# A change to a kernel

A Trainium2 kernel in Tile. Each change is traced through the code before it is run; then its result is given, and at the end why.

## The inputs

From the reference program:

~~~python
D_MODEL = 2048
BATCH = 1
SEQ = 256
DEPTH = 1
DEC_BATCH = 1
DEC_SEQ = 32
PAST_LEN = 512
CHUNK = 64
D_POOL = 1024
POOL_WINDOWS = (2, 4, 8, 16)
N_POOL_GROUPS = 4
POOL_GROUP = D_POOL // N_POOL_GROUPS
POOL_HIST = max(POOL_WINDOWS) - 1
D_SSD = 2048
SSD_HEAD_DIM = 64
SSD_HEADS = D_SSD // SSD_HEAD_DIM
SSD_GROUPS = 2
HEADS_PER_GROUP = SSD_HEADS // SSD_GROUPS
D_STATE = 128
SSD_CONV = 4
CONV_DIM = D_SSD + 2 * SSD_GROUPS * D_STATE
D_MIX = D_POOL + D_SSD
D_IN_PROJ = D_POOL + D_SSD + CONV_DIM + SSD_HEADS
D_FF = 5632
FFN_CONV = 3
EPS = 1e-6
kernel_name = "pool_ssd_hybrid_streaming_step"
_drawn_inputs = setup_inputs
def setup_inputs(seed: int = 0) -> dict:
    key = jax.random.key(seed)
    ks = jax.random.split(key, 32)
    f32 = jnp.float32
    nrm = lambda k, shape, sc: jax.random.normal(k, shape, f32) * sc
    gain = lambda k, shape: 1.0 + 0.1 * jax.random.normal(k, shape, f32)
    dt0 = jnp.exp(jax.random.uniform(ks[10], (DEPTH, SSD_HEADS), f32, np.log(1e-3), np.log(1e-1)))
    return {
        "x_prompt": nrm(ks[0], (BATCH, SEQ, D_MODEL), 1.0),
        "x_sample": nrm(ks[1], (DEC_BATCH, DEC_SEQ, D_MODEL), 1.0),
        "cache_pool": nrm(ks[2], (DEPTH, DEC_BATCH, POOL_HIST, D_POOL), 1.0),
        "state_ssd_conv": nrm(ks[3], (DEPTH, DEC_BATCH, SSD_CONV - 1, CONV_DIM), 1.0),
        "state_ssd": nrm(ks[4], (DEPTH, DEC_BATCH, SSD_HEADS, SSD_HEAD_DIM, D_STATE), 0.1),
        "state_ffn_conv": nrm(ks[5], (DEPTH, DEC_BATCH, FFN_CONV - 1, 2 * D_FF), 1.0),
        "norm_mix_pre": gain(ks[6], (DEPTH, D_MODEL)),
        "w_in": nrm(ks[7], (DEPTH, D_MODEL, D_IN_PROJ), D_MODEL ** -0.5),
        "w_pool": nrm(ks[8], (DEPTH, N_POOL_GROUPS, POOL_GROUP, POOL_GROUP), POOL_GROUP ** -0.5),
        "pool_scale": gain(ks[9], (DEPTH, D_POOL)),
        "ssd_conv_w": nrm(ks[11], (DEPTH, SSD_CONV, CONV_DIM), SSD_CONV ** -0.5),
        "ssd_conv_b": nrm(ks[12], (DEPTH, CONV_DIM), 0.02),
        "ssd_dt_bias": dt0 + jnp.log(-jnp.expm1(-dt0)),
        "ssd_a_log": jnp.log(jax.random.uniform(ks[13], (DEPTH, SSD_HEADS), f32, 1.0, 16.0)),
        "ssd_d": gain(ks[14], (DEPTH, SSD_HEADS)),
        "ssd_norm": gain(ks[15], (DEPTH, D_SSD)),
        "w_out": nrm(ks[16], (DEPTH, D_MIX, D_MODEL), D_MIX ** -0.5),
        "norm_mix_post": gain(ks[17], (DEPTH, D_MODEL)),
        "norm_ffn_pre": gain(ks[18], (DEPTH, D_MODEL)),
        "w_up": nrm(ks[19], (DEPTH, D_MODEL, 2 * D_FF), D_MODEL ** -0.5),
        "ffn_conv_w": nrm(ks[20], (DEPTH, FFN_CONV, 2 * D_FF), FFN_CONV ** -0.5),
        "ffn_conv_b": nrm(ks[21], (DEPTH, 2 * D_FF), 0.02),
        "w_down": nrm(ks[22], (DEPTH, D_FF, D_MODEL), D_FF ** -0.5),
        "norm_ffn_post": gain(ks[23], (DEPTH, D_MODEL)),
    }
def setup_inputs(seed=0):
    import zlib
    import numpy as np
    out = dict(_drawn_inputs(seed))
    spreads = {}
    factors = {'ffn_conv_b': 3.462}
    for name, (base, spread) in spreads.items():
        noise = np.random.default_rng([zlib.crc32(name.encode()), seed]).standard_normal(out[name].shape)
        drawn = base * np.exp(spread * noise) if base else spread * noise
        out[name] = __import__('jax').numpy.asarray(drawn.astype(out[name].dtype))
    for name, factor in factors.items():
        out[name] = (out[name] * factor).astype(out[name].dtype)
    return out
~~~

## The kernel

This version passes the check below. Parts that the changes do not touch are left out, as marked.

~~~python
from contextlib import ExitStack
import concourse.bass as bass
import concourse.tile as tile
from concourse import mybir
from concourse._compat import with_exitstack
from concourse.masks import make_identity
F32 = mybir.dt.float32
F32R = mybir.dt.float32r
AF = mybir.ActivationFunctionType
ALU = mybir.AluOpType
AX = mybir.AxisListType
PSUM = bass.MemoryType.PSUM
DRAM = bass.MemoryType.DRAM
P = 128
TC = {"schedule_with_timeline_sim": True}
D_MODEL = 2048
NP_ = 256
NS = 32
NT = NP_ + NS
D_POOL = 1024
D_SSD = 2048
CONV = 2560
HEADS = 32
D_FF = 5632
EPS = 1e-6
KD = D_MODEL // P
NX = D_SSD // P
NF = D_FF // P
NXC = CONV // P
NU = D_POOL // P
BLK = ((0, P), (P, P), (NP_, NS))
WINDOWS = (2, 4, 8, 16)
HALF = NF // 2
MW = 416
EVAC = 100
SUMS_AFTER = 2
XS_RATE = (0, 0, 1, 0, 1, 0, 1, 0)
Z_RATE = (1, 0, 1, 1, 0, 1, 1, 0)
TAIL = NT - P
NB = 768
NW = NB + HEADS
CHUNKS = ((0, 1), (1, 1), (2, 1), (3, 1), (4, 1), (5, 1), (6, 2), (8, 2), (10, 2), (12, 2), (14, 2))
BUSY = 11
TURNED = 6
PIECES = ((6, 4), (10, 6))
# ... lines 46 to 83 left out
):
    nc = tc.nc
    act, dve, pool, pe, sp = nc.scalar, nc.vector, nc.gpsimd, nc.tensor, nc.sync
    def rows(ap):
        return ap.rearrange("o (t p) -> (o t) p", p=P)
    def rows3(ap):
        return ap.rearrange("o r (t p) -> (o r t) p", p=P)
    def rows4(ap):
        return ap.rearrange("o b r (t p) -> (o b r t) p", p=P)
    const = ctx.enter_context(tc.tile_pool(name="const", bufs=1))
    wpool = ctx.enter_context(tc.tile_pool(name="wpool", bufs=4))
    apool = ctx.enter_context(tc.tile_pool(name="apool", bufs=16))
    bpool = ctx.enter_context(tc.tile_pool(name="bpool", bufs=20))
    acc_ps = ctx.enter_context(tc.tile_pool(name="acc_ps", bufs=5, space=PSUM))
    aux_ps = ctx.enter_context(tc.tile_pool(name="aux_ps", bufs=3, space=PSUM))
    dram = ctx.enter_context(tc.tile_pool(name="dram", bufs=1, space=DRAM))
    def aux(shape, name):
        return aux_ps.tile(shape, F32, tag="aux", name=name)
    def atile(name):
        return apool.tile([P, 2, NT], F32R, tag="a", name=name)
    def btile(name):
        return bpool.tile([P, NT], F32, tag="b", name=name)
    def split_from(a, src, scale=None):
        if scale is None:
            act.activation(a[:, 0, :], src, AF.Copy)
            dve.tensor_tensor(a[:, 1, :], src, a[:, 0, :].bitcast(F32), op=ALU.subtract)
        else:
            return (
                act.activation(a[:, 0, :], src, AF.Copy, scale=scale),
                dve.scalar_tensor_tensor(
                    a[:, 1, :], src, scale, a[:, 0, :].bitcast(F32), op0=ALU.mult, op1=ALU.subtract
                ),
            )
    ahead = [0]
    pin = tc.keep_in_program_order
    def fetch_w(view, kb, nk, c0, nc_):
        raw = wpool.tile([P, nk, nc_], F32, tag="raw", name="raw")
        with tc.high_priority(offset=ahead[0]):
            if view is win:
                for k0, k1, src in ((0, TURNED, win0),) + tuple((k, k + n, w) for (k, n), w in zip(PIECES, view)):
                    a, b = max(k0, kb), min(k1, kb + nk)
                    if a < b:
                        sp.dma_start(out=raw[:, a - kb : b - kb, :], in_=src[:, a - k0 : b - k0, c0 : c0 + nc_])
            else:
                sp.dma_start(out=raw, in_=view[:, kb : kb + nk, c0 : c0 + nc_])
        return raw
    def split_w(raw, kb, nk, nc_, after=()):
        out = []
        step = min(nk, 1024 // nc_)
        for k in range(0, nk, step):
            n = min(step, nk - k)
            hi = wpool.tile([P, n, nc_], F32R, tag="hi", name="whi")
            lo = wpool.tile([P, n, nc_], F32R, tag="lo", name="wlo")
# ... lines 137 to 143 left out
        return out
    def mm3(out, wh, wl, a, start, stop, then=lambda ins: ins):
        then(pe.matmul(out, wh, a[:, 0, :], start=start, stop=False))
        then(pe.matmul(out, wh, a[:, 1, :], start=False, stop=False))
        then(pe.matmul(out, wl, a[:, 0, :], start=False, stop=stop))
    def project(view, groups, acts, ksplit, before=None, done=None, spare=(), hold=(), behind=None, wait=()):
        n_all = sum(-(-w // P) for _, w in groups)
        accs = [acc_ps.tile([P, NT], F32, tag="acc", name="acc") for m in range(n_all - len(spare))]
        accs.extend(spare)
        k_first, k_last = ksplit[0][0], ksplit[-1][0] + ksplit[-1][1] - 1
        after = before(*ksplit[0]) if before else None
# ... lines 155 to 175 left out
    def blocks_out(d, t, src, pool_):
        s = pool_.tile([P, NT], F32, tag="blocks", bufs=1, name="blocks")
        dve.transpose(s, src)
        dv = d[:, t * P : (t + 1) * P].rearrange("(j r) (i f) -> i r j f", r=32, f=32)
        for i in range(4):
            sp.dma_start(out=dv[i], in_=s[32 * i : 32 * (i + 1), :].rearrange("r (j f) -> r j f", f=32))
    K16 = [(0, 8), (8, 8)]
    ones = const.tile([P, P], F32, name="ones")
    pool.memset(ones, 1.0)
    upool = ExitStack()
    up_ = upool.enter_context(tc.tile_pool(name="upool", bufs=1))
    start = ExitStack()
    xin = start.enter_context(tc.tile_pool(name="xin", bufs=1))
    busy = xin.tile([P, NT], F32R, name="busy")
    for o, n in BLK:
        pin(dve.tensor_copy(busy[:, o : o + n], ones[:, 0:n]))
    ident = const.tile([P, P], F32, name="ident")
    make_identity(nc, ident)
    x0 = [wpool.tile([P, TURNED * P], F32, tag="hi", name="x0") for b in range(2)]
    x0s = wpool.tile([NS, TURNED * P], F32, tag="lo", name="x0s")
    xt = xin.tile([P, 9, NS * (KD - TURNED)], F32, name="xt")
    win = [w_in[0, k * P : (k + n) * P, :].rearrange("(p j) w -> p j w", p=P) for k, n in PIECES]
    win0 = w_in[0, 0 : TURNED * P, :].rearrange("(k p) w -> p k w", p=P)
    O_Z, O_X = D_POOL, D_POOL + D_SSD
    O_B, O_DT = O_X + D_SSD, O_X + CONV
    raws = []
    def first_input(queue, b, c):
        pin(queue.dma_start(out=x0[b][:, c], in_=x_prompt[0, b * P : (b + 1) * P, c]))
    def columns_of(c):
        k, n = PIECES[c]
        return slice(NS * (k - TURNED), NS * (k - TURNED + n))
    def input_load(c):
        k, n = PIECES[c]
        f = slice(k * P, (k + n) * P)
        for i in range(4):
            pool.dma_start(
                out=xt[NS * i : NS * (i + 1), 0:8, columns_of(c)],
                in_=x_prompt[0, :, f].rearrange("(b t) (i w) -> i t b w", t=NS, i=4)[i],
            )
        for i in range(4):
            pool.dma_start(
                out=xt[NS * i : NS * (i + 1), 8, columns_of(c)], in_=x_sample[0, :, f].rearrange("t (i w) -> i t w", i=4)[i]
            )
    def piece(kb):
        c = int(kb >= PIECES[1][0])
        return c, kb - PIECES[c][0]
    def first_load(kb, n):
        raw = wpool.tile([P, n, NW], F32, tag="raw", name="raw")
        if kb < TURNED:
            src = win0[:, kb : kb + n]
        else:
            c, j = piece(kb)
            src = win[c][:, j : j + n]
        pin(sp.dma_start(out=raw[:, :, 2 * P :], in_=src[:, :, O_B : O_B + NW - 2 * P]))
        pin(sp.dma_start(out=raw[:, :, : 2 * P], in_=src[:, :, D_POOL - 2 * P : D_POOL]))
        raws.append(raw)
    g_mix_pre = const.tile([P, KD], F32, name="g0")
    g_in = xin.tile([TURNED, P], F32, name="g_in")
    pin(act.dma_start(out=g_in, in_=norm_mix_pre[0, 0 : TURNED * P].rearrange("(k p) -> k p", p=P)))
    for b in range(2):
        first_input(sp, b, slice(0, 2 * P))
    pin(act.dma_start(out=x0s, in_=x_sample[0, :, 0 : TURNED * P]))
# ... lines 238 to 243 left out
    tri = const.tile([P, P], F32, name="tri")
# ... lines 245 to 247 left out
    eps_t = const.tile([P, 1], F32, name="eps_t")
    pool.memset(eps_t, EPS)
    warm = const.tile([P, 1], F32, name="warm")
    pin(act.activation(warm, eps_t, AF.Copy))
    rec = const.tile([P, 16], F32, name="rec")
    for t in range(16):
        pool.memset(rec[:, t : t + 1], 1.0 / (t + 1))
    scan_one = const.tile([HEADS, NT], F32, name="scan_one")
# ... lines 256 to 258 left out
    sel = const.tile([HEADS, 2], F32, name="sel")
    pick = const.tile([HEADS, NX], F32, name="pick")
# ... lines 261 to 263 left out
    sel64 = const.tile([HEADS, 2, 64], F32, name="sel64")
    dve.tensor_copy(sel64, sel.unsqueeze(2).broadcast_to([HEADS, 2, 64]))
    NE = 4
    ebuf = []
    for i in range(NE):
        e = const.tile([P, 326], F32, name=f"ebuf{i}")
# ... lines 270 to 276 left out
    for i in range(4):
        e = up_.tile([P, 350], F32, name=f"ubuf{i}")
        pool.memset(e, 0.0)
        ubuf.append(e)
    pb_in = xin.tile([108, P], F32, name="pb_in")
# ... lines 282 to 285 left out
    pa_in = xin.tile([124, P], F32, name="pa_in")
# ... lines 287 to 292 left out
    pc_in = xin.tile([120, P], F32, name="pc_in")
    pool.dma_start(out=pc_in, in_=rows4(cache_pool))
    pf_in = xin.tile([NF * 2, 6, P], F32, name="pf_in")
# ... lines 296 to 300 left out
    hp = const.tile([HEADS, 3], F32, name="hp")
    for i, v in enumerate((ssd_dt_bias, ssd_a_log, ssd_d)):
        pool.dma_start(out=hp[:, i : i + 1], in_=v.rearrange("o h -> h o"))
    def columns(src, n, name, copy=None):
        o = const.tile([P, n], F32, name=name)
        p_ = aux([P, n], "pt")
        pin(pe.transpose(p_, src, ident[:n, :n]))
        if copy is None:
            pin(dve.tensor_copy(o, p_))
        else:
            copy.append((o, p_))
        return o
    xn = []
    xT = []
    xT_d = dram.tile([D_MODEL, NT], F32, name="xT_d")
    first = [aux([P, NT], "acc_x") for _ in range(2)]
    first += [acc_ps.tile([P, NT], F32, tag="acc", name="acc") for _ in range(5)]
    def keep_busy(n):
        for _ in range(n):
            pin(pe.matmul(first[1], busy[:, 0:P], busy, start=True, stop=True))
# ... lines 321 to 323 left out
    ssum = xin.tile([P, 12], F32, name="ssum")
    junk = wpool.tile([P, TURNED * P], F32, tag="lo", name="junk")
    sel4 = xin.tile([P, NS], F32, name="sel4")
    dve.tensor_reduce(sel4, ident.rearrange("p (i t) -> p t i", i=4), axis=AX.X, op=ALU.add)
    spots = xin.tile([P, 9, NS], F32, name="spots")
    pf = const.tile([P, 6, NF * 2], F32, name="pf")
# ... lines 330 to 332 left out
    def turn_first(t):
        p_ = aux([P, NT], "pt")
        for b in range(2):
            pin(pe.transpose(p_[:, b * P : (b + 1) * P], x0[b][:, t * P : (t + 1) * P], ident))
            keep_busy(0 if t else 2)
        pin(pe.transpose(p_[:, NP_:], x0s[:, t * P : (t + 1) * P], ident[:NS, :NS]))
        return p_
    def prepare(i, p_=None):
        kb, n = CHUNKS[i]
        raw = raws.pop(0)
        w = xin.tile([P, n, 2 * NW + HEADS], F32R, tag="w", bufs=3, name="w")
        hi, lo = w[:, :, :NW], w[:, :, NW : 2 * NW]
        tiles = range(kb, kb + n)
# ... lines 346 to 389 left out
    SQUARES = {7: range(3), 8: range(3, 6), 9: range(6, 9)}
    early = ExitStack()
    early.enter_context(tc.high_priority(offset=2000))
    p_ = turn_first(0)
    keep_busy(3)
    ahead_w = [prepare(0, p_)]
    for i, (kb, n) in enumerate(CHUNKS):
        if TURNED <= i + 1 < len(CHUNKS):
            ahead_w.append(prepare(i + 1))
        if i == len(CHUNKS) - 1:
# ... lines 400 to 412 left out
            rstd = const.tile([P, NT], F32, tag="spread", bufs=3, name="rstd")
# ... lines 414 to 450 left out
    pah = const.tile([P, 100], F32, name="pah")
    act.activation(pah, pa[:, 0:100], AF.Copy, scale=0.5)
    p_scale = pa[:, 100:108]
    g_ssd = const.tile([P, NX], F32, name="g_ssd")
# ... lines 455 to 457 left out
    mp = mixer.enter_context(tc.tile_pool(name="mixer", bufs=1))
    sc_stage = const.tile([P, 2, 3, NXC], F32, name="sc_stage")
    np_stage = const.tile([P, 2, 15, NU], F32, name="np_stage")
# ... lines 461 to 465 left out
    def conv_in(i, p_):
        e = ebuf[n_conv[0] % NE]
        n_conv[0] += 1
        with tc.high_priority(offset=EVAC):
            dve.tensor_tensor(e[:, 3:259], p_[:, :NP_], rstd[:, :NP_], op=ALU.mult)
            dve.tensor_tensor(e[:, 262:294], p_[:, NP_:], rstd[:, NP_:], op=ALU.mult)
        pool.tensor_copy(e[:, 259:262], hist_c[:, :, i])
        return e
    def conv_out(i, e, out):
# ... lines 475 to 477 left out
        c = mp.tile([P, 291], F32, tag="conv", bufs=2, name="conv")
# ... lines 479 to 483 left out
        th = mp.tile([P, 291], F32, tag="tanh", bufs=2, name="tanh")
# ... lines 485 to 489 left out
    def pool_in(i, p_):
        u = u_of[i] = ubuf[n_u[0] % 4]
        n_u[0] += 1
        with tc.high_priority(offset=EVAC):
            dve.tensor_tensor(u[:, 15:271], p_[:, :NP_], rstd[:, :NP_], op=ALU.mult)
            dve.tensor_tensor(u[:, 286:318], p_[:, NP_:], rstd[:, NP_:], op=ALU.mult)
        pool.tensor_copy(u[:, 271:286], hist_u[:, :, i])
# ... lines 497 to 511 left out
    v = mp.tile([HEADS, NT], F32, tag="z", bufs=4, name="v")
    v_lo = mp.tile([HEADS, NT], F32, tag="sq", bufs=2, name="v_lo")
# ... lines 514 to 518 left out
    for i in range(2):
        pool_in(NU - 2 + i, first[i])
    xs_ps = [project(win, [(O_X, 256)], xn, K16, wait=last_split)]
    for t in range(KD):
        if t < TURNED:
# ... lines 524 to 528 left out
        pin(sp.dma_start(out=to, in_=xT[t]))
    xs_in = {}
    def htile(name, n=NT, tag=None):
        return mp.tile([HEADS, n], F32, tag=tag or name, name=name, bufs={"z": 4}.get(tag, 2) if tag else 1)
# ... lines 533 to 556 left out
    g = mp.tile([HEADS, 4, MW], F32, tag="m", bufs=2, name="g")[:, 0, :]
# ... lines 558 to 566 left out
    g_d = dram.tile([HEADS, MW], F32, name="g_d")
    sp.dma_start(out=g_d, in_=g)
# ... lines 569 to 572 left out
    tok = mp.tile([P, 3, 2, HEADS], F32, name="tok")
    tokd = const.tile([P, 3, HEADS], F32, name="tokd")
    for b, (o, go) in enumerate(((0, 0), (P, 256), (TAIL, MW - P))):
        p_ = aux([P, 3, HEADS], "ptok")
# ... lines 577 to 586 left out
    p_ = aux([P, 2 * NX], "phv")
    pe.matmul(p_, sel64.rearrange("h r q -> h (r q)"), hv, start=True, stop=True)
    dcol = const.tile([P, 2 * NX], F32, name="dcol")
# ... lines 590 to 595 left out
    b_d = dram.tile([NT, 2 * P], F32, name="b_d")
    cbt = mp.tile([P, 2, MW], F32, name="cbt")
    pool.memset(cbt, 0.0)
    for gi in range(2):
        blocks_out(b_d, gi, bc[gi], mp)
        p_ = aux([P, MW], "pcb")
# ... lines 602 to 609 left out
    h0v = state_ssd.rearrange("o b (t r) q n -> (r q) (o b t) n", r=2)
    hpv = new_ssd_p.rearrange("o b (t r) q n -> (r q) (o b t) n", r=2)
    hsv = new_ssd_s.rearrange("o b (t r) q n -> (r q) (o b t) n", r=2)
    xs = []
    ready = []
    def ssd_first(q):
        gb = mp.tile([P, 4, MW], F32, tag="gb", bufs=2, name="gb")
        pool.dma_start(out=gb, in_=g_d[4 * q : 4 * q + 4, :].unsqueeze(0).broadcast_to([P, 4, MW]))
        h0 = mp.tile([P, 2 * P], F32, tag="h0", bufs=2, name="h0")
# ... lines 619 to 623 left out
        h0t = mp.tile([P, 2, P], F32, tag="h0t", bufs=2, name="h0t")
        dve.transpose(h0t.rearrange("p i c -> p (i c)"), h0)
        ce = mp.tile([P, 4, NS], F32, tag="ce", bufs=2, name="ce")
        act.activation(ce, gb[:, :, 384:], AF.Exp)
        cs = bc[2 + q // 4][:, NP_:]
        dve.tensor_tensor(ce, ce, cs.unsqueeze(1).broadcast_to([P, 4, NS]), op=ALU.mult)
        ready.append((gb, h0t, ce))
    tokens = {}
    def ssd_tokens(q):
        xk = mp.tile([P, 3, 2 * P], F32, tag="xk", bufs=2, name="xk")
        c = slice(2 * q * P, (2 * q + 2) * P)
        pool.dma_start(out=xk[:, 0:2, :], in_=xs_d[:NP_, c].rearrange("(b p) c -> p b c", p=P))
        pool.dma_start(out=xk[:, 2, :], in_=xs_d[TAIL:, c])
        tokens[q] = xk
    def ssd_quad(q):
        gi = q // 4
# ... lines 640 to 643 left out
        xw = mp.tile([P, 3, 2 * P], F32, tag="xw", bufs=2, name="xw")
# ... lines 645 to 648 left out
        m = mp.tile([P, 4, MW], F32, tag="m", bufs=2, name="m")
# ... lines 650 to 678 left out
        for i in range(2):
            t = 2 * q + i
            dve.scalar_tensor_tensor(xs[t], xs[t], dcol[:, t : t + 1], ys[i], op0=ALU.mult, op1=ALU.add)
    def token_sums(p_, sq, first_, last_, pin=False):
        for b, o in enumerate((0, P, NT - P)):
            ins = pe.matmul(
                p_[:, b : b + 1], sq[:, o : o + P], ones[:, 0:1],
                start=first_ and b == 0, stop=last_ and b == 2, skip_group_check=True,
            )
            if pin:
                tc.keep_in_program_order(ins)
    def token_rstd(p_, scale, name):
        o = const.tile([P, 3], F32, tag="trs", bufs=2, name=name)
        act.activation(o, p_[:, 0:3], AF.Sqrt, bias=eps_t, scale=scale)
        dve.reciprocal(o, o)
        return o
    sums_at = []
    def spread(rs, name, pin=False, out=None):
        p_ = aux([P, NT], name) if out is None else out
        for b, (o, n) in enumerate(BLK):
            ins = pe.matmul(
                p_[:, o : o + n], rs[:, b : b + 1].broadcast_to([P, P]), ident[:, P - n :], start=True, stop=True
            )
            if pin:
                tc.keep_in_program_order(ins)
        return p_
    def rstd_all(sq, scale, name, pin=False):
        p_ = aux([P, NT], "psum_t")
        ins = pe.matmul(p_, ones, sq, start=True, stop=True)
        if pin:
            tc.keep_in_program_order(ins)
            sums_at.append(ins)
        with tc.high_priority(offset=800 if pin else 0):
            o = const.tile([P, NT], F32, tag="spread", bufs=3, name=name)
            act.activation(o, p_, AF.Sqrt, bias=eps_t, scale=scale)
            dve.reciprocal(o, o)
        return o
    def copy_out(p_, pool_, name):
        o = pool_.tile([P, NT], F32, tag="spread", bufs=3, name=name)
        act.activation(o, p_, AF.Copy)
        return o
    def sq_add(accum, src, pool_, first_):
        if first_:
            act.activation(accum, src, AF.Square)
        else:
            q = pool_.tile([P, NT], F32, tag="sq", bufs=2, name="sq")
            act.activation(q, src, AF.Square)
            pool.tensor_tensor(accum, accum, q, op=ALU.add)
    gsum = [mp.tile([P, NT], F32, tag="gsum", bufs=2, name="gsum") for _ in range(2)]
    zs = {}
    def gate_in(t, p_):
        z = mp.tile([P, NT], F32, tag="z", bufs=4, name="z")
        with tc.high_priority(offset=EVAC):
            dve.tensor_tensor(z, p_, rstd, op=ALU.mult)
        zs[t] = z
    def gate_silu(t):
        th = mp.tile([P, NT], F32, tag="tanh", bufs=2, name="tanh_z")
        act.activation(th, zs[t], AF.Tanh, scale=0.5)
        dve.scalar_tensor_tensor(zs[t], th, 1.0, zs[t], op0=ALU.add, op1=ALU.mult)
    def gate_mul(t):
        dve.tensor_tensor(xs[t], xs[t], zs[t], op=ALU.mult)
        sq_add(gsum[t // 8], xs[t], mp, t % 8 == 0)
    def xs_evac(i, ps):
        for j in range(2):
            xs_in[2 * i + j] = conv_in(2 * i + j, ps[j])
    def xs_conv(i):
        for j in range(2):
            o = btile("xs")
            conv_out(2 * i + j, xs_in[2 * i + j], o)
            blocks_out(xs_d, 2 * i + j, o, mp)
            xs.append(o)
    xs_d = dram.tile([NT, D_SSD], F32, name="xs_d")
    xs_evac(0, xs_ps[0])
    quads = list(range(NX // 2))
    gates = list(range(NX))
    done = [-1]
    rg = []
    def run_quads(n):
        for _ in range(n):
            if quads and 2 * quads[0] + 1 < len(xs):
                done[0] = 2 * quads[0] + 1
                ssd_quad(quads.pop(0))
    def run_gates():
        while gates and gates[0] in zs and gates[0] <= done[0]:
            gate_mul(gates.pop(0))
    for i in range(1, NX // 2):
        if XS_RATE[i]:
            ssd_tokens(quads[0])
        ps = project(win, [(O_X + 256 * i, 256)], xn, K16)
        xs_evac(i, ps)
        xs_conv(i - 1)
        run_quads(XS_RATE[i])
    for i in range(NX // 2):
        if Z_RATE[i]:
            ssd_tokens(quads[0])
        ps = project(win, [(O_Z + 256 * i, 256)], xn, K16)
        for j in range(2):
            gate_in(2 * i + j, ps[j])
        if i == 0:
            xs_conv(NX // 2 - 1)
        if i == 5:
            rg.append(rstd_all(gsum[0], 0.25 / 1024, "rg0"))
# ... lines 781 to 785 left out
        if i > 5:
            for t in range(4 * i - 24, 4 * i - 20):
                dve.tensor_tensor(xs[t], xs[t], rg[0], op=ALU.mult)
    run_quads(NX)
    run_gates()
    for i in (NU - 2, NU - 1):
        rows_ = mp.tile([P, 4, MW], F32, tag="m", bufs=2, name="win_m")
        u, cur = u_of[i], pool_window(i, (rows_[:, j, :318] for j in range(4)))
        for c in (slice(15, 271), slice(286, 318)):
            dve.scalar_tensor_tensor(
                u[:, c], cur[:, c], 1.0 / WINDOWS[i // 2], u[:, c], op0=ALU.mult, op1=ALU.subtract
            )
    assert not gates and not quads
    def state_out(stage, n, outs, pool_):
        for s in range(2):
            p_ = aux([n, P], "pso")
            pe.transpose(p_, stage[:, s, :], ident)
            o = pool_.tile([P, P], F32, tag="so", bufs=2, name="so")
            act.activation(o[:n, :], p_, AF.Copy)
            sp.dma_start(out=outs[s], in_=o[:n, :])
    ups = [project(win, [(512, 256)], xn, K16)]
    rg.append(rstd_all(gsum[1], 0.25 / 1024, "rg1"))
    mixer.close()
    outp = ExitStack()
    op_ = outp.enter_context(tc.tile_pool(name="outp", bufs=1))
    uin = {}
    mix = [None] * (NU + NX)
    def pool_tile(i):
        u = u_of[i]
        cur = pool_window(i, (op_.tile([P, 318], F32, tag="win", bufs=3, name="win") for _ in range(4)))
        w = WINDOWS[i // 2]
        d = op_.tile([P, NT], F32, tag="dpool", bufs=2, name="dpool")
        dve.scalar_tensor_tensor(d[:, :NP_], cur[:, 15:271], 1.0 / w, u[:, 15:271], op0=ALU.mult, op1=ALU.subtract)
        dve.scalar_tensor_tensor(d[:, NP_:], cur[:, 286:318], 1.0 / w, u[:, 286:318], op0=ALU.mult, op1=ALU.subtract)
        a = op_.tile([P, 2, NT], F32R, tag="du", bufs=4, name="du")
        split_from(a, d)
        uin[i] = a
    def pool_parts(i):
        a = op_.tile([P, 2, NT], F32R, tag="du", bufs=4, name="du")
        for o, n, c in ((0, NP_, 15), (NP_, NS, 286)):
            src = u_of[i][:, c : c + n]
            act.activation(a[:, 0, o : o + n], src, AF.Copy)
            dve.tensor_tensor(a[:, 1, o : o + n], src, a[:, 0, o : o + n].bitcast(F32), op=ALU.subtract)
        uin[i] = a
    wpv = w_pool.rearrange("o g (k p) c -> p (o g k) c", p=P)
    def pool_group(i):
        raw = fetch_w(wpv, 2 * i, 2, 0, 256)
        wq = split_w(raw, 0, 2, 256)[0]
        for j in range(2):
            o = aux([P, NT], "acc_x") if j else acc_ps.tile([P, NT], F32, tag="acc", name="acc")
            c = slice(j * P, (j + 1) * P)
            for k, hi, lo in wq:
                mm3(o, hi[:, c], lo[:, c], uin[2 * i + k], k == 0, k == 1)
            a = op_.tile([P, 2, NT], F32R, name=f"mixp{2 * i + j}")
            split_from(a, o, p_scale[:, 2 * i + j : 2 * i + j + 1])
            mix[2 * i + j] = a
    for n, i in enumerate((2, 1, 0)):
        ps = ups.pop() if n == 0 else project(win, [(256 * i, 256)], xn, K16)
        for j in range(2):
            pool_in(2 * i + j, ps[j])
        if n:
            pool_group(i + 2)
        for t in range(2 * i + 2, 2 * i + 4):
            if n:
                pool_tile(t)
            else:
                pool_parts(t)
        for t in range(8 + 3 * n, min(11 + 3 * n, NX)):
            tc.keep_in_program_order(dve.tensor_tensor(xs[t], xs[t], rg[1], op=ALU.mult))
    for t in range(NX):
        a = atile("mixs")
        split_from(a, xs[t], g_ssd[:, t : t + 1])
        mix[NU + t] = a
# ... lines 859 to 862 left out
    xT = op_.tile([P, KD, NT], F32, name="xT2")
    x1 = []
    msum = op_.tile([P, NT], F32, name="msum")
    p_m = aux([P, NT], "psum_m")
    tc.keep_in_program_order(act.activation(warm, eps_t, AF.Sqrt))
    last_sq = []
    def mix_out(p_):
        m = len(x1)
        o = btile("mg")
        if m < KD - 2:
            sq_add(msum, p_, op_, m == 0)
        else:
            q = op_.tile([P, NT], F32, name=f"msq{m}")
            with tc.high_priority(offset=400):
                act.activation(q, p_, AF.Square)
            last_sq.append(q)
        if m == KD - 1:
            for i, q in enumerate(last_sq):
                if i:
                    state_mm(LATE, *late_in[0], pin=True)
                tc.keep_in_program_order(pe.matmul(p_m, ones, q, start=False, stop=i == 1))
        act.activation(o, p_, AF.Copy, scale=g_mix_post[:, m : m + 1])
        x1.append(o)
    btok = op_.tile([P, 2, 3, P], F32, name="btok")
    for gi in range(2):
        c = slice(gi * P, (gi + 1) * P)
        sp.dma_start(out=btok[:, gi, 0:2, :], in_=b_d[:NP_, c].rearrange("(b p) c -> p b c", p=P))
        pool.memset(btok[: P - NS, gi, 2, :], 0.0)
        sp.dma_start(out=btok[P - NS :, gi, 2, :], in_=b_d[NP_:, c])
    def state_in(t, spare=False, ahead_=False):
        if spare:
            xw, a = btile("xw_p"), btile("xw_s")
            xp, xq, h = xw[:, : 2 * P], a[:, :P], a[:, P : 2 * P]
        else:
            a = atile("xw_a") if ahead_ else op_.tile([P, 2, NT], F32R, tag="du", bufs=4, name="xw")
            a = a.rearrange("p r c -> p (r c)").bitcast(F32)
            xp, xq, h = a[:, : 2 * P], a[:, 2 * P : 3 * P], a[:, 3 * P : 4 * P]
        c = slice(t * P, (t + 1) * P)
        w = tokd[:, :, 2 * t : 2 * t + 2]
        pool.dma_start(out=xp.rearrange("p (b c) -> p b c", b=2), in_=xs_d[:NP_, c].rearrange("(b p) c -> p b c", p=P))
        pool.dma_start(out=xq, in_=xs_d[TAIL:, c])
        pool.dma_start(out=h, in_=h0v[:, t, :])
        for x_, w_, n in ((xp, w[:, 0:2, :], 2), (xq, w[:, 2:3, :], 1)) if spare else ((a[:, : 3 * P], w, 3),):
            o = x_.rearrange("p (b r q) -> p b r q", b=n, r=2)
            dve.tensor_tensor(o, o, w_.unsqueeze(3).broadcast_to([P, n, 2, 64]), op=ALU.mult)
        dve.tensor_scalar(h, h, dcol[:, NX + t : NX + t + 1], None, op0=ALU.mult)
        return xp, xq, h
    def state_mm(t, xp, xq, h, pin=False):
        gi = t // 8
        st = acc_ps.tile([P, 2, P], F32, tag="acc", name="pst")
        for o, x_, b in ((0, xp[:, :P], 0), (0, xp[:, P:], 1), (1, xq, 2)):
            ins = pe.matmul(st[:, o, :], x_, btok[:, gi, b, :], start=b != 1, stop=b != 0)
            if pin:
                tc.keep_in_program_order(ins)
        ho = (
            op_.tile([P, 2 * NT], F32, tag=f"mixp{t - LATE}", bufs=1, name="ho")
            if pin else op_.tile([P, 318], F32, tag="win", bufs=3, name="ho")
        )[:, : 2 * P].rearrange("p (r c) -> p r c", r=2)
        act.activation(ho, st, AF.Copy)
        pool.tensor_tensor(ho[:, 1, :], ho[:, 1, :], h, op=ALU.add)
        sp.dma_start(out=hpv[:, t, :], in_=ho[:, 0, :])
        sp.dma_start(out=hsv[:, t, :], in_=ho[:, 1, :])
    LATE = NX - 8
    late_in = []
    def mix_before(g):
        def hook(kb, n):
            if g == 0 and kb == 0:
                pool_group(1)
                pool_group(0)
            if g == 7 and kb == 0:
                pe.matmul(p_m, ones, msum, start=True, stop=False)
        return hook
    for grp in ((0, 1), (2,), (3,), (4,), (5,), (6,), (7,)):
        project(
            wov, [(256 * c, 256) for c in grp], mix, [(8, 8), (16, 8), (0, 8)],
            mix_before(grp[0]), lambda m, p_: mix_out(p_),
        )
        if grp[0] < 6:
            for t in range(LATE * (grp[0] - 2) // 4, LATE * (grp[0] - 1) // 4) if grp[0] else ():
                state_mm(t, *state_in(t))
        elif grp[0] == 6:
            late_in[:] = [state_in(t, t >= LATE + 4) for t in range(LATE, NX - 2)]
        if grp[0] == 0:
            sp.dma_start(out=xT, in_=xT_d.rearrange("(k q) n -> q k n", q=P))
            state_out(sc_stage.rearrange("p s r t -> p s (r t)"), 60, (rows4(new_sconv_p), rows4(new_sconv_s)), op_)
        if grp[0] == 2:
            state_out(np_stage.rearrange("p s r t -> p s (r t)"), 120, (rows4(new_pool_p), rows4(new_pool_s)), op_)
    late_in += [state_in(t, ahead_=True) for t in range(NX - 2, NX)]
    rm = const.tile([P, NT], F32, tag="spread", bufs=3, name="rm")
    tc.keep_in_program_order(act.activation(rm, p_m, AF.Sqrt, bias=eps_t, scale=1.0 / D_MODEL))
    tc.keep_in_program_order(dve.reciprocal(rm, rm))
    for t in range(LATE + 1, NX):
        state_mm(t, *late_in[t - LATE], pin=True)
    up_acc = [aux([P, NT], "acc_x") for _ in range(2)]
    hn = []
    late = []
    xsum = op_.tile([P, NT], F32, name="xsum")
    squares = {}
    for s in range(KD + 2):
        if s < KD:
            tc.keep_in_program_order(dve.tensor_tensor(x1[s], x1[s], rm, op=ALU.mult))
            tc.keep_in_program_order(dve.tensor_tensor(x1[s], x1[s], xT[:, s, :], op=ALU.add))
        if 0 <= s - 1 < KD:
            t = s - 1
            a = atile("hn")
            hi = act.activation(a[:, 0, :], x1[t], AF.Copy, scale=g_ffn_pre[:, t : t + 1])
            lo = dve.scalar_tensor_tensor(
                a[:, 1, :], x1[t], g_ffn_pre[:, t : t + 1], a[:, 0, :].bitcast(F32),
                op0=ALU.mult, op1=ALU.subtract,
            )
            tc.keep_in_program_order(lo)
            if t == 0:
                late.extend((hi, lo))
            q = xsum if t == 0 else op_.tile([P, NT], F32, tag="sq", bufs=2, name="sq")
# ... lines 977 to 979 left out
        if 0 < s - 2:
            tc.keep_in_program_order(dve.tensor_tensor(xsum, xsum, squares.pop(s - 2), op=ALU.add))
    norm_2 = []
    x1d = dram.tile([NT, D_MODEL], F32, name="x1d")
# ... lines 984 to 986 left out
    fp = ffn.enter_context(tc.tile_pool(name="ffn", bufs=1))
    wuv = w_up.rearrange("o (k p) c -> p (o k) c", p=P)
    wdv = w_down.rearrange("o (k p) c -> p (o k) c", p=P)
    fc_stage = fp.tile([P, 2, 2, 2 * NF], F32, name="fc_stage")
    nconv = [0]
    def fconv(i, p_):
# ... lines 993 to 1002 left out
        c = fp.tile([P, 290], F32, tag="fc", bufs=6, name="fc")
        act.activation(c, e[:, 0:290], AF.Identity, bias=pf[:, 3, i : i + 1], scale=pf[:, 0, i : i + 1])
        for r_ in range(1, 3):
            dve.scalar_tensor_tensor(c, e[:, r_ : r_ + 290], pf[:, r_, i : i + 1], c, op0=ALU.mult, op1=ALU.add)
        return c
    f = []
    def finish_pair(cg, cv):
        act.activation(cg, cg, AF.Silu)
        fr = fp.tile([P, NT], F32, tag="fr", bufs=2, name="fr")
        dve.tensor_tensor(fr[:, :NP_], cg[:, :NP_], cv[:, :NP_], op=ALU.mult)
        dve.tensor_tensor(fr[:, NP_:], cg[:, 258:], cv[:, 258:], op=ALU.mult)
        a = fp.tile([P, 2, NT], F32R, tag="fa", bufs=23, name="fa")
        split_from(a, fr)
        f.append(a)
    conv_ = {}
    def up(tiles, spare=()):
        each = [(kind, j0 + i) for kind, j0, n in tiles for i in range(n)]
        waiting = []
        def out(m, p_):
            waiting.append((each[m], p_))
            if not norm_2 and m == SUMS_AFTER:
                norm_2.append(rstd_all(xsum, 1.0 / D_MODEL, "r2", pin=True))
            while norm_2 and waiting:
                (kind, j), p_ = waiting.pop(0)
                conv_[kind, j] = fconv(kind * NF + j, p_)
        project(
            wuv, [(kind * D_FF + j * P, n * P) for kind, j, n in tiles], hn,
            [(0, 4), (4, 4), (8, 4), (12, 4)] if spare else K16, done=out, spare=spare,
            hold=tuple(late) if spare else (), behind=sums_at if spare else None,
        )
    def up_half(lo_, hi_):
        for j in range(lo_, hi_, 2):
            if j == 0:
                up(((0, 0, 2), (1, 0, 2), (0, 2, 2), (1, 2, 1)), up_acc)
            else:
                if j != 2:
                    up(((0, j, 2),))
                up(((1, j, 2),) if j != 2 else ((1, 3, 1),))
                for t in range(j - 2, j) if j <= KD else ():
                    blocks_out(x1d, t, x1[t], fp)
            for q in range(j, j + 2):
                finish_pair(conv_.pop((0, q)), conv_.pop((1, q)))
    part = []
    up_half(0, HALF)
    for m in range(0, KD, 2):
        for p_ in project(wdv[:, 0:HALF, :], [(m * P, 256)], f[:HALF], [(0, 8), (8, 8), (16, 6)]):
            o = btile("part")
            act.activation(o, p_, AF.Copy)
            part.append(o)
    up_half(HALF, NF)
    for s, o_ in enumerate((new_fconv_p, new_fconv_s)):
        p_ = aux([2 * NF, 2, P], "pfo")
        for r_ in range(2):
            pe.transpose(p_[:, r_, :], fc_stage[:, s, r_, :], ident)
        so = fp.tile([2 * NF, 2, P], F32, tag="fso", bufs=1, name="fso")
        act.activation(so, p_, AF.Copy)
        sp.dma_start(out=o_.rearrange("o b r (t p) -> t (o b r) p", p=P), in_=so)
    f2 = f[HALF:]
    fsum = fp.tile([P, NT], F32, tag="fc", bufs=6, name="fsum")
    tc.keep_in_program_order(act.activation(warm, eps_t, AF.Sqrt))
    xr = []
    for q in range(4):
        for b in range(2):
            t = apool.tile([P, 512], F32, tag="a", name="xr")
            sp.dma_start(out=t, in_=x1d[b * P : (b + 1) * P, 512 * q : 512 * (q + 1)])
            xr.append(t)
    xr_s = apool.tile([P, 512], F32, tag="a", name="xr_s")
    for q in range(4):
        sp.dma_start(out=xr_s[NS * q : NS * (q + 1), :], in_=x1d[NP_:NT, 512 * q : 512 * (q + 1)])
    ft = [apool.tile([P, 512], F32, tag="a", name="ft") for _ in range(6)]
    ft_s = apool.tile([P, 512], F32, tag="a", name="ft_s")
    p_f0 = aux([P, 1], "psum_f0")
    p_f = aux([P, 2], "psum_f")
    fd = dram.tile([NT, D_MODEL], F32, name="fd")
    def to_tokens(t):
        blocks_out(fd, t, part[t], fp)
        q, n = t // 4, (t % 4 + 1) * P
        if t % 4 == 3 or t == KD - 3:
            c = slice(512 * q, 512 * q + n)
            for b in range(2):
                sp.dma_start(out=ft[2 * q + b][:, :n], in_=fd[b * P : (b + 1) * P, c])
            sp.dma_start(out=ft_s[NS * q : NS * (q + 1), :n], in_=fd[NP_:NT, c])
    def other_sums(sq, first_):
        pin(pe.matmul(p_f[:, 0:1], sq[:, P:NP_], ones[:, 0:1], start=first_, stop=False, skip_group_check=True))
        for q in range(4):
            pin(pe.matmul(
                p_f[NS * q : NS * q + NS, 1:2], sq[:, NP_:], ones[:, 0:1],
                start=False, stop=not first_ and q == 3, skip_group_check=True,
            ))
    def factors(src, bias, n, name):
        o = const.tile([P, 2], F32, tag="trs", bufs=2, name=name)[:, :n]
        pin(act.activation(o, src, AF.Sqrt, bias=bias, scale=1.0 / D_MODEL))
        pin(dve.reciprocal(o, o))
        return o
    def down_out(t, p_):
        dve.tensor_tensor(part[t], part[t], p_, op=ALU.add)
        sq_add(fsum, part[t], fp, t == 0)
        act.activation(part[t], part[t], AF.Copy, scale=g_ffn_post[:, t : t + 1])
    n_tok = [0]
    for m in range(0, KD - 2, 2):
        def hook(kb, n):
            if m and kb == 16:
                while n_tok[0] < m:
                    to_tokens(n_tok[0])
                    n_tok[0] += 1
# ... lines 1108 to 1111 left out
    A, B = KD - 2, KD - 1
# ... lines 1113 to 1116 left out
    for (kb, n), raw in zip(K22, raws):
        for k in range(0, n, 4):
            m = min(4, n - k)
            if len(parts) < 4:
                hi = wpool.tile([P, m, 256], F32R, tag="hi", name="whi")
                lo = wpool.tile([P, m, 256], F32R, tag="lo", name="wlo")
            else:
                rest = wpool.tile([P, 2, 4, 256], F32R, tag="raw", name="wlast")
# ... lines 1125 to 1128 left out
    late_ = wpool.tile([P, 6 * P], F32, tag="raw", name="late")
    ft.append(late_[:, : 4 * P])
    g_row = late_[:, 4 * P :]
    sp.dma_start(out=g_row, in_=norm_ffn_post[:, A * P :].broadcast_to([P, 2 * P]))
    ft.append(bpool.tile([P, NT], F32, tag="b", name="ft3"))
    p_1 = [acc_ps.tile([P, 2, NT - P], F32, tag="acc", name="acc") for t in (A, B)]
    p_0 = acc_ps.tile([P, 2 * P], F32, tag="acc", name="acc_t")
    last = acc_ps.tile([P, 4 * P], F32, tag="acc", name="pft")
    last_s = aux([P, 2 * P], "pft")
    def add_to(t, c, p_):
        return pin(dve.tensor_tensor(part[t][:, c], part[t][:, c], p_, op=ALU.add))
    def turn(t):
        c = slice((t - A) * P, (t - A + 1) * P)
        pin(pe.transpose(last[:, 2 * P + c.start : 2 * P + c.stop], part[t][:, P:NP_], ident))
        pin(pe.matmul(last_s[P - NS :, c], part[t][:, NP_:], ident, start=True, stop=True))
# ... lines 1144 to 1159 left out
    bias_0 = fp.tile([P, 1], F32, name="bias_0")
    pin(dve.tensor_scalar(bias_0, p_f0, 1.0 / D_MODEL, EPS, op0=ALU.mult, op1=ALU.add))
    pin(act.activation(last[:, : 2 * P], ft[7][:, : 2 * P], AF.Copy))
    sq = [fp.tile([P, NT], F32, tag="fr", bufs=2, name="fsq") for t in (A, B)]
# ... lines 1164 to 1182 left out
    def y_out(q, b, rf):
        x = xr[2 * q + b]
        f_ = last if (q, b) == (3, 1) else ft[2 * q + b]
        pin(dve.scalar_tensor_tensor(x, f_, rf, x, op0=ALU.mult, op1=ALU.add))
        pin(sp.dma_start(out=y_prompt[0][b * P : (b + 1) * P, 512 * q : 512 * (q + 1)], in_=x))
# ... lines 1188 to 1190 left out
    pin(sp.dma_start(out=y_sample[0].rearrange("s (q c) -> q s c", q=4), in_=xr_s))
    y_out(3, 1, rf[:, 0:1])
    sum_0 = fp.tile([P, 1], F32, name="sum_0")
    sq_0 = fp.tile([P, 290], F32, tag="fc", bufs=6, name="sq_0")
    pin(act.activation(sq_0[:, : 2 * P], p_0, AF.Square, accum_out=sum_0))
    pin(dve.tensor_tensor(ft[6][:, 2 * P :], p_0, g_row, op=ALU.mult))
    p_y = acc_ps.tile([P, 512], F32, tag="acc", name="py_")
    pin(pe.matmul(p_y, ident, xr[0], start=True, stop=False))
    rf = factors(sum_0, bias_0, 1, "rf0")
    diag = fp.tile([P, P], F32, tag="fc", bufs=6, name="diag")
    pin(act.activation(diag, ident, AF.Copy, scale=rf[:, 0:1]))
    pin(pe.matmul(p_y, diag, ft[0], start=False, stop=True))
# ... lines 1203 to 1205 left out
    pin(act.dma_start(out=y_prompt[0][0:P, 0:512], in_=xr[0]))
    y_out(3, 0, rf[:, 0:1])
    ffn.close()
_INS = [
# ... lines 1210 to 1214 left out
_OUTS = [
# ... lines 1216 to 1218 left out
def kernel(**inputs):
# ... lines 1220 to 1224 left out
    for name in _INS:
        a = _np.ascontiguousarray(inputs[name])
        arrays[f"in_{name}"] = a
        args.append(nc.dram_tensor(f"in_{name}", a.shape, mybir.dt.from_np(a.dtype), kind="ExternalInput").ap())
    for i, shape in enumerate(_OUTS):
        args.append(nc.dram_tensor(f"out_{i}", shape, F32, kind="ExternalOutput").ap())
# ... lines 1231 to 1235 left out
~~~

## The check

Each version is built for the chip and then run in the instruction-level simulator with its race detector on. The run must end, and the outputs must be finite and agree with the reference within bounds. A version can fail by a data race, a semaphore race, a deadlock, NaN or inf, wrong values, a read of memory that it has not written, or a refusal by the build. The simulator fills memory that was never written with NaN and refuses most reads of bytes that still belong to an earlier tile. Tile gives a tile its slot at its first write; tiles of one tag take their slots in the order in which the code first writes them, while other ready work may be reordered; a deadlock over slots is found when the kernel is built.

## Change 1, to the kernel above

~~~diff
--- before.py
+++ after.py
@@ -879,7 +879,7 @@
         if m == KD - 1:
             for i, q in enumerate(last_sq):
                 if i:
-                    state_mm(LATE, *late_in[0], pin=True)
+                    state_mm(LATE, *late_in[0])
                 tc.keep_in_program_order(pe.matmul(p_m, ones, q, start=False, stop=i == 1))
         act.activation(o, p_, AF.Copy, scale=g_mix_post[:, m : m + 1])
         x1.append(o)
@@ -887,37 +887,78 @@
     for gi in range(2):
         c = slice(gi * P, (gi + 1) * P)
         sp.dma_start(out=btok[:, gi, 0:2, :], in_=b_d[:NP_, c].rearrange("(b p) c -> p b c", p=P))
-        pool.memset(btok[: P - NS, gi, 2, :], 0.0)
-        sp.dma_start(out=btok[P - NS :, gi, 2, :], in_=b_d[NP_:, c])
-    def state_in(t, spare=False, ahead_=False):
-        if spare:
-            xw, a = btile("xw_p"), btile("xw_s")
-            xp, xq, h = xw[:, : 2 * P], a[:, :P], a[:, P : 2 * P]
+        if gi:
+            pool.memset(btok[: P - NS, gi, 2, :], 0.0)
+            sp.dma_start(out=btok[P - NS :, gi, 2, :], in_=b_d[NP_:, c])
         else:
-            a = atile("xw_a") if ahead_ else op_.tile([P, 2, NT], F32R, tag="du", bufs=4, name="xw")
-            a = a.rearrange("p r c -> p (r c)").bitcast(F32)
-            xp, xq, h = a[:, : 2 * P], a[:, 2 * P : 3 * P], a[:, 3 * P : 4 * P]
+            for j in range(4):
+                sp.dma_start(out=btok[NS * j : NS * (j + 1), gi, 2, :], in_=b_d[NP_:, c])
+    p_ = aux([P, HEADS], "pwq")
+    wq = op_.tile([P, 2, 2], F32, name="wq")
+    for j in range(4):
+        c = slice(NS * j, NS * (j + 1))
+        pe.matmul(p_[c, :], ident[:, P - NS :], tokd[:, 2, :], start=True, stop=True)
+        dve.tensor_copy(wq[c], p_[c, 0:16].rearrange("p (g j r) -> p j g r", g=2, j=4)[:, j])
+    def states_of(g):
+        def four(name):
+            t = op_.tile([P, 2, NT], F32R, tag="du", bufs=4, name=name)
+            return t.rearrange("p r c -> p (r c)").bitcast(F32)[:, : 4 * P]
+        c = slice(4 * g * P, (4 * g + 4) * P)
+        xp = [four("xw").rearrange("p (b c) -> p b c", b=2) for _ in range(2)]
+        h = four("h").rearrange("p (j n) -> p j n", j=4)
+        xq = op_.tile([P, 318], F32, tag="win", bufs=3, name="xq")[:, :P]
+        for i, x_ in enumerate(xp):
+            ci = slice(c.start + 2 * P * i, c.start + 2 * P * (i + 1))
+            pool.dma_start(out=x_, in_=xs_d[:NP_, ci].rearrange("(b p) c -> p b c", p=P))
+        for j in range(4):
+            pool.dma_start(
+                out=xq[NS * j : NS * (j + 1), :], in_=xs_d[NP_:, c.start + P * j : c.start + P * (j + 1)]
+            )
+        pool.dma_start(out=h, in_=h0v[:, 4 * g : 4 * g + 4, :])
+        for i, x_ in enumerate(xp):
+            w = tokd[:, 0:2, 8 * g + 4 * i : 8 * g + 4 * i + 4]
+            o = x_.rearrange("p b (r q) -> p b r q", r=4)
+            dve.tensor_tensor(o, o, w.unsqueeze(3).broadcast_to([P, 2, 4, 64]), op=ALU.mult)
+        o = xq.rearrange("p (r q) -> p r q", r=2)
+        dve.tensor_tensor(o, o, wq[:, g, :].unsqueeze(2).broadcast_to([P, 2, 64]), op=ALU.mult)
+        dve.tensor_tensor(
+            h, h, dcol[:, NX + 4 * g : NX + 4 * g + 4].unsqueeze(2).broadcast_to([P, 4, P]), op=ALU.mult
+        )
+        st, st_s = acc_ps.tile([P, 4, P], F32, tag="acc", name="pst"), aux([P, 4, P], "pst_s")
+        for j in range(4):
+            for b in range(2):
+                pe.matmul(
+                    st[:, j, :], xp[j // 2][:, b, P * (j % 2) : P * (j % 2 + 1)], btok[:, 0, b, :],
+                    start=b == 0, stop=b == 1,
+                )
+        for j in range(4):
+            r_ = slice(NS * j, NS * (j + 1))
+            pe.matmul(st_s[:, j, :], xq[r_, :], btok[r_, 0, 2, :], start=True, stop=True)
+        ho = four("ho").rearrange("p (j n) -> p j n", j=4)
+        act.activation(ho, st, AF.Copy)
+        dve.tensor_tensor(h, h, st_s, op=ALU.add)
+        sp.dma_start(out=hpv[:, 4 * g : 4 * g + 4, :], in_=ho)
+        sp.dma_start(out=hsv[:, 4 * g : 4 * g + 4, :], in_=h)
+    def state_in(t, ahead_=False):
+        a = atile("xw_a") if ahead_ else op_.tile([P, 2, NT], F32R, tag="du", bufs=4, name="xw")
+        a = a.rearrange("p r c -> p (r c)").bitcast(F32)
+        xp, xq, h = a[:, : 2 * P], a[:, 2 * P : 3 * P], a[:, 3 * P : 4 * P]
         c = slice(t * P, (t + 1) * P)
         w = tokd[:, :, 2 * t : 2 * t + 2]
         pool.dma_start(out=xp.rearrange("p (b c) -> p b c", b=2), in_=xs_d[:NP_, c].rearrange("(b p) c -> p b c", p=P))
         pool.dma_start(out=xq, in_=xs_d[TAIL:, c])
         pool.dma_start(out=h, in_=h0v[:, t, :])
-        for x_, w_, n in ((xp, w[:, 0:2, :], 2), (xq, w[:, 2:3, :], 1)) if spare else ((a[:, : 3 * P], w, 3),):
-            o = x_.rearrange("p (b r q) -> p b r q", b=n, r=2)
-            dve.tensor_tensor(o, o, w_.unsqueeze(3).broadcast_to([P, n, 2, 64]), op=ALU.mult)
+        o = a[:, : 3 * P].rearrange("p (b r q) -> p b r q", b=3, r=2)
+        dve.tensor_tensor(o, o, w.unsqueeze(3).broadcast_to([P, 3, 2, 64]), op=ALU.mult)
         dve.tensor_scalar(h, h, dcol[:, NX + t : NX + t + 1], None, op0=ALU.mult)
         return xp, xq, h
-    def state_mm(t, xp, xq, h, pin=False):
+    def state_mm(t, xp, xq, h):
         gi = t // 8
         st = acc_ps.tile([P, 2, P], F32, tag="acc", name="pst")
         for o, x_, b in ((0, xp[:, :P], 0), (0, xp[:, P:], 1), (1, xq, 2)):
-            ins = pe.matmul(st[:, o, :], x_, btok[:, gi, b, :], start=b != 1, stop=b != 0)
-            if pin:
-                tc.keep_in_program_order(ins)
-        ho = (
-            op_.tile([P, 2 * NT], F32, tag=f"mixp{t - LATE}", bufs=1, name="ho")
-            if pin else op_.tile([P, 318], F32, tag="win", bufs=3, name="ho")
-        )[:, : 2 * P].rearrange("p (r c) -> p r c", r=2)
+            pin(pe.matmul(st[:, o, :], x_, btok[:, gi, b, :], start=b != 1, stop=b != 0))
+        ho = op_.tile([P, 2 * NT], F32, tag=f"mixp{t - LATE}", bufs=1, name="ho")
+        ho = ho[:, : 2 * P].rearrange("p (r c) -> p r c", r=2)
         act.activation(ho, st, AF.Copy)
         pool.tensor_tensor(ho[:, 1, :], ho[:, 1, :], h, op=ALU.add)
         sp.dma_start(out=hpv[:, t, :], in_=ho[:, 0, :])
@@ -937,9 +978,8 @@
             wov, [(256 * c, 256) for c in grp], mix, [(8, 8), (16, 8), (0, 8)],
             mix_before(grp[0]), lambda m, p_: mix_out(p_),
         )
-        if grp[0] < 6:
-            for t in range(LATE * (grp[0] - 2) // 4, LATE * (grp[0] - 1) // 4) if grp[0] else ():
-                state_mm(t, *state_in(t))
+        if grp[0] in (2, 4):
+            states_of(grp[0] // 2 - 1)
         elif grp[0] == 6:
             late_in[:] = [state_in(t, t >= LATE + 4) for t in range(LATE, NX - 2)]
         if grp[0] == 0:
@@ -952,7 +992,7 @@
     tc.keep_in_program_order(act.activation(rm, p_m, AF.Sqrt, bias=eps_t, scale=1.0 / D_MODEL))
     tc.keep_in_program_order(dve.reciprocal(rm, rm))
     for t in range(LATE + 1, NX):
-        state_mm(t, *late_in[t - LATE], pin=True)
+        state_mm(t, *late_in[t - LATE])
     up_acc = [aux([P, NT], "acc_x") for _ in range(2)]
     hn = []
     late = []
~~~

### Trace

1. Hunks in order.
- `mix_out`: `state_mm` loses its `pin` argument.
- `btok`: group 1 keeps memset plus DMA; group 0, block 2, gets four DMAs of `b_d[NP_:, c]`, one per quadrant.
- New: aux tile `pwq` [128, 32], SBUF `wq` [128, 2, 2], four matmul and copy pairs.
- New `states_of(g)`: four tiles of tag `du` (bufs 4), one of `win` (bufs 3), `st` of tag `acc`, `st_s` of tag `aux`, each [128, 4, 128] fp32.
- `state_in` loses `spare`; its signature is now `(t, ahead_=False)`.
- `state_mm` always pins and always uses tag `mixp{t - LATE}`.
- Output loop: `states_of(0)` at group 2, `states_of(1)` at group 4. The line `state_in(t, t >= LATE + 4)` is unchanged.
- Last loop: `pin=True` dropped.

2. Does `pin` resolve in `state_mm`? With the parameter gone it names the outer `pin = tc.keep_in_program_order`. All remaining calls have t from 8 to 15, which were the pinned case before, so tags `mixp0` to `mixp7` are as they were.

3. `btok`. For gi = 0, partitions 0-31, 32-63, 64-95 and 96-127 of `btok[:, 0, 2, :]` each receive the 32 sample rows, so all 128 are written without the memset. `state_mm` now sees only `gi = t // 8 = 1`, whose zeros remain. Every read of `btok` has a writer.

4. `wq`. `ident[:, 96:]` as the stationary operand is [128, 32] and picks rows 96-127 of `tokd[:, 2, :]`. `TAIL` is 160, so those rows are tokens 256-287, the samples. Output j goes to `p_[32j:32j+32, :]`. These are column tiles with K = 128, in disjoint quadrants of one bank, each a single `start=True, stop=True` matmul. The Trainium skill's page "TensorE: Matmul & The Clock Gate" allows output start partitions 0, 32, 64 and 96. The copy takes column 8g + 2j + r, which is head 2t + r for t = 4g + j: g = 0, j = 0 gives heads 0 and 1; g = 1, j = 3 gives 14 and 15. The indices agree with `tokd[:, :, 2 * t : 2 * t + 2]`. The writes of `tokd` are left out.

5. Indices in `states_of`. For g = 1, `c` is 512:1024. `xp[0]` holds columns 512:768 (heads 8-11, `w` 8:12) and `xp[1]` holds 768:1024 (heads 12-15, `w` 12:16). `xp[j // 2][:, b, P * (j % 2) : ...]` is tile 4 + j. `dcol[:, 20:24]` matches `NX + t`. Both SBUF inputs of each `tensor_tensor` start at partition 0, and `h + st_s` has one PSUM input. The arithmetic matches the removed path.

6. Slots of `du` in `states_of`. `xw`, `xw`, `h` and `ho` make four tiles for four slots, first written in that order. The earlier holders are the `uin` tiles, read by `pool_group(1)` and `pool_group(0)` in group 0's hook. The second call takes slots freed by the first call's matmuls and stores. No cycle forms here.

7. The `st` matmuls. `st` is 4 × 128 × 4 = 2048 bytes, one bank. The order is j0 b0 start, j0 b1, j1 b0 start, and so on. Each group finishes before the next start clears the bank's bits, and all are full K = 128 matmuls on one queue, so the sums hold.

8. The `st_s` matmuls. The line is `pe.matmul(st_s[:, j, :], xq[r_, :], btok[r_, 0, 2, :], start=True, stop=True)`.
- j = 0: operands on partitions 0-31, output on all 128 partitions, bytes 0-511.
- j = 1: operands on 32-63, bytes 512-1023.
- j = 3: operands on 96-127, bytes 1536-2047.
`st_s` is also 2048 bytes, so all four outputs lie in one bank and cover the same four quadrants. The operand start partition sets the row tile, so these are four different row tiles. Are they ordered? The Trainium skill's page "PSUM — Partial Sum Buffer" states that different row tiles may not access one bank at the same time, that software must synchronise them, and that such writes raise a collision or give wrong sums. Tile gives two TensorE instructions queue order only, and that order does not suffice across these four row tiles writing one bank; a PSUM tile of its own for each would separate them. The columns are disjoint, so no data dependency links the four, and no line puts a wait between them. Matmuls on distinct row groups start a few nanoseconds apart and overlap. This is a PSUM bank conflict, first met in `states_of(0)`.

9. The unchanged call `state_in(t, t >= LATE + 4) for t in range(8, 14)`. The second positional argument now binds to `ahead_`. Tiles 8-11 take the four `du` slots as before. Tiles 12 and 13 take `atile("xw_a")`, tag `a` with 16 slots, where they used to take `btile`. The 16 `mixs` tiles fill all 16 slots, and `project` of group 7 reads them. So the DMAs for t = 12 and 13 hold until group 7's matmuls release slots. Is there a cycle?
- Group 7's matmuls need weights and accumulators. `fetch_w` uses the `sp` queue, and the body of `split_w` is partly left out.
- `state_mm(8)` inside `mix_out` at m = 15 needs `late_in[0]`, a `du` tile written before tile 12.
- Group 7's `sq_add` is not reached, since m = 14 and 15 take the `else` branch.
- The DVE lines of `state_in` are not pinned, so ready work may pass them, and the first writes of tag `a` stay in code order: 12, 13, 14, 15.
The printed lines show a delay and no cycle.

10. The later demand on tag `a`. The ksplit `[(8, 8), (16, 8), (0, 8)]` frees all `mixs` slots during group 7. Four `xw_a` tiles are freed by `state_mm(12)` to `state_mm(15)`, whose pinned matmuls precede the 16 `hn` tiles and need only `acc` and `mixp` slots that group 7 releases. All 16 `hn` tiles then fit.

11. Aux slots, three in all. `p_m` is first written in group 7's hook, so it holds no slot earlier. `pwq` is freed after four copies, `st_s` after one add, and `pso` after one copy. There is no shortage. SBUF grows by `wq` alone, 16 bytes a partition before padding.

12. Weighing. Indices, writers and slot counts close. The changed meaning of the positional argument costs time, and a slot deadlock at build is possible only through unseen lines of `project` or `split_w`. The fault that the printed lines show is the four row-tile matmuls into the single bank of `st_s`, unordered on every schedule, reached at group 2 before any output depends on later code. The forecast is a data race in the form of a PSUM bank conflict.

Verdict before the run: it fails with a data race (chance of passing: 14 in 100).

### Result

The version failed with a data race.

~~~text
PsumBankConflict: PSUM bank conflict (core 0): PE WRITE(pst_s_5038) and the earlier PE WRITE(pst_s_5038) both use PSUM bank 7, partitions 0-31, and nothing orders them: the earlier instruction is PE instruction #2835 and engine PE is only synchronized with PE instructions through #2730. PSUM collision: two Tensor Engine matmuls from different row tiles (stationary operands at SBUF partitions 0 and 32, tiling mode 32x128) write the same PSUM bank quadrant (partitions 0-127 and 0-127) without ordering. The PE array runs different row tiles of one tiling mode concurrently; on trn2 this is NRT error 1004 (PSUM_COLLISION) at 4 or more fp32 columns per matmul and silently wrong sums at 1-2 columns.
Prior Instruction I-5047 :  PE Matmult wait:S[DMAHW3_49]>=464 out=[dt.float32@pst_s_5038_set:[[512, 128], [1, 128]]] in=[dt.float32@btok_4384_set+256:[[768, 32], [1, 128]], dt.float32@xq_5025_set:[[318, 32], [1, 128]]] start_tensor_calc=True stop_tensor_calc=True tile_size=(32, 128) tile_position=(0, 0)  update:S[PE_49]++1
Current Instruction I-5048 :  PE Matmult wait:S[DMAHW4_49]>=464 out=[dt.float32@pst_s_5038_set+128:[[512, 128], [1, 128]]] in=[dt.float32@btok_4384_set+24832:[[768, 32], [1, 128]], dt.float32@xq_5025_set+10176:[[318, 32], [1, 128]]] start_tensor_calc=True stop_tensor_calc=True tile_size=(32, 128) tile_position=(32, 0)  update:S[PE_49]++1
~~~

## Trying a fix

Step 8 found this fault. I-5047 and I-5048 are the j = 0 and j = 1 matmuls: stationary operands at partitions 0 and 32, both writing `pst_s_5038` in bank 7, with PE synchronized only through #2730. Here each row tile gets its own PSUM tile.

~~~diff
--- before.py
+++ after.py
@@ -925,5 +925,5 @@
             h, h, dcol[:, NX + 4 * g : NX + 4 * g + 4].unsqueeze(2).broadcast_to([P, 4, P]), op=ALU.mult
         )
-        st, st_s = acc_ps.tile([P, 4, P], F32, tag="acc", name="pst"), aux([P, 4, P], "pst_s")
+        st = acc_ps.tile([P, 4, P], F32, tag="acc", name="pst")
         for j in range(4):
             for b in range(2):
@@ -934,8 +934,9 @@
         for j in range(4):
             r_ = slice(NS * j, NS * (j + 1))
-            pe.matmul(st_s[:, j, :], xq[r_, :], btok[r_, 0, 2, :], start=True, stop=True)
+            st_s = aux([P, P], "pst_s")
+            pe.matmul(st_s, xq[r_, :], btok[r_, 0, 2, :], start=True, stop=True)
+            dve.tensor_tensor(h[:, j, :], h[:, j, :], st_s, op=ALU.add)
         ho = four("ho").rearrange("p (j n) -> p j n", j=4)
         act.activation(ho, st, AF.Copy)
-        dve.tensor_tensor(h, h, st_s, op=ALU.add)
         sp.dma_start(out=hpv[:, 4 * g : 4 * g + 4, :], in_=ho)
         sp.dma_start(out=hsv[:, 4 * g : 4 * g + 4, :], in_=h)
~~~

Two live tiles never share a bank. The tag `aux` has three slots for four tiles, so a later row tile reuses a bank only after the DVE add that read the earlier product, and that add waited for its matmul. Each add needs only `h` and its own product, so no cycle is seen. The remaining risk is the reuse of `du`, `win` or tag `a` in code not reached by the first run, or a different schedule; passing is likely. Chance of passing: 83 in 100.

The patched version passed the check.

The run confirms the cure in the simulator; the patched version was not run on a chip. Each product now has a bank of its own while it is live, and the only order added among the four matmuls is the wait for a reused slot, since four tiles share three slots. The patch keeps the quadrant-packed operands and gives up the single add over four products. With three `aux` slots, at most three of the four row-tile matmuls can be in flight at once. The printed lines show no second place to mend.

## Why change 1 failed

The rule that decides the case, from the Trainium skill's page "PSUM — Partial Sum Buffer", is that different row tiles may not write one bank at the same time, and software must synchronise them. Before the change, `state_mm` contracted over all 128 partitions of a zero-padded `btok`, so it had no row tiles. A chip can meet the same fault: for such writes, when they overlap, that page gives a collision error at four or more fp32 columns per matmul, and each of these writes 128.

The trace in hindsight. Step 8 decided it. Steps 4, 9 and 12 rested on left-out lines: the writes of `tokd`, and parts of the bodies of `project` and `split_w`. The build completed, so the slot deadlock left open in steps 9 and 12 did not occur. The patched version differs only inside `states_of`, so it keeps `state_in(t, t >= LATE + 4)` bound to `ahead_`, the `wq` matmuls and the indices. Its pass agrees in the simulator with steps 3 to 6, 9 and 10.

To carry over. When a change makes matmuls contract over operand slices that start at different partitions, as here at 0, 32, 64 and 96, check whether two different row tiles write the same PSUM bank and quadrant. If they do, and in one tiling mode, one cure is to give each row tile a PSUM tile of its own, another to make the later matmul wait until the earlier one has completed. Disjoint columns of one bank and TensorE queue order do not separate different row tiles of one tiling mode.
